# A change to a kernel

A Trainium2 kernel in Tile. Each change is traced through the code before it is run; then its result is given, and at the end why.

## The inputs

From the reference program:

~~~python
D_MODEL = 1024
BATCH = 1
SEQ = 2048
DEPTH = 2
N_MIXERS = 2
N_ATTN_LAYERS = (DEPTH + 1) // 2
N_REC_LAYERS = DEPTH // 2
HEAD_DIM = 64
N_HEADS = D_MODEL // HEAD_DIM
N_KV_HEADS = 2
GROUP = N_HEADS // N_KV_HEADS
ATTN_WIDTH = N_HEADS * HEAD_DIM
KV_WIDTH = N_KV_HEADS * HEAD_DIM
ATTN_IN = 2 * ATTN_WIDTH + 2 * KV_WIDTH
WINDOW = 128
ATTN_BLOCK = 128
ROPE_THETA = 500000.0
ROPE_DIM = HEAD_DIM // 4
REC_HEADS = 8
REC_KEY_DIM = 128
REC_VALUE_DIM = D_MODEL // REC_HEADS
FORGET_DIM = REC_HEADS * REC_KEY_DIM
REC_WIDTH = REC_HEADS * REC_VALUE_DIM
REC_IN = 2 * FORGET_DIM + 2 * REC_WIDTH
REC_CHUNK = 32
NORM_EPS = 1e-6
DEPTH_2 = 1
D_MIX = D_MODEL
GLA_HEADS = 4
GLA_DK = 64
GLA_DV = 128
GLA_KW = GLA_HEADS * GLA_DK
GLA_VW = GLA_HEADS * GLA_DV
GLA_GATE_RANK = 16
GLA_TAU = 16.0
GLA_CHUNK = 64
RWKV_HEAD = 64
RWKV_W = D_MIX - GLA_VW
RWKV_HEADS = RWKV_W // RWKV_HEAD
RWKV_DECAY_RANK = 64
RWKV_A_RANK = 64
RWKV_GN_EPS = 64e-5
GLA_IN = sum(GLA_SPLITS)
def setup_inputs(seed=0):
    out = dict(first_inputs(seed))
    for name, value in second_inputs(seed + 1).items():
        if name != "x":
            out[name + "_2"] = value
    return out
def setup_inputs(seed=0):
    import zlib
    import numpy as np
    out = dict(_drawn_inputs(seed))
    spreads = {}
    factors = {'attn_sinks': 5.612,
     'rec_gnorm_w': 3.957,
     'gla_gate_bias_2': 4.971,
     'gla_norm_w_2': 4.459,
     'rwkv_w_up_2': 4.257,
     'rwkv_a0_2': 6.77,
     'rwkv_k_k_2': 4.081,
     'rwkv_k_a_2': 3.382,
     'rwkv_ln_w_2': 4.76,
     'rwkv_ln_b_2': 22.312}
    for name, (base, spread) in spreads.items():
        noise = np.random.default_rng([zlib.crc32(name.encode()), seed]).standard_normal(out[name].shape)
        drawn = base * np.exp(spread * noise) if base else spread * noise
        out[name] = __import__('jax').numpy.asarray(drawn.astype(out[name].dtype))
    for name, factor in factors.items():
        out[name] = (out[name] * factor).astype(out[name].dtype)
    return out
~~~

## The kernel

This version passes the check below. Parts that the changes do not touch are left out, as marked.

~~~python
import math
from contextlib import ExitStack
import numpy as np
import concourse.bass as bass
import concourse.tile as tile
from concourse import mybir
from concourse._compat import with_exitstack
F32 = mybir.dt.float32
F32R = mybir.dt.float32r
BF16 = mybir.dt.bfloat16
I32 = mybir.dt.int32
AF = mybir.ActivationFunctionType
ALU = mybir.AluOpType
AX = mybir.AxisListType
PSUM = bass.MemoryType.PSUM
DRAM = bass.MemoryType.DRAM
P = 128
D = 1024
TQ = 512
MXB = 1
NK = D // P
EPS = 1e-6
GN_EPS = 64e-5
MASKED = -1e30
MAGIC = 12582912.0
EXPM05 = math.exp(-0.5)
def _two_pi_parts(n=5, bits=7):
    parts, rest = [], 2.0 * math.pi
    for _ in range(n - 1):
        step = 2.0 ** (math.floor(math.log2(rest)) - bits + 1)
        part = math.floor(rest / step) * step
        parts.append(part)
        rest -= part
    parts.append(rest)
    return parts
TWO_PI = _two_pi_parts()
def shape_constants():
# ... lines 38 to 52 left out
    lv[:, 0] = np.where(s == t, 0.5, 0.0)
    for n, m in enumerate((1, 2, 4, 8, 16)):
        pair = (s // (2 * m)) == (t // (2 * m))
        lv[:, n + 1] = pair & ((s // m) % 2 == 0) & ((t // m) % 2 == 1)
# ... lines 57 to 61 left out
    same = (i[:, None] // 64) == (i[None, :] // 64)
# ... lines 63 to 83 left out
def rec_stack(ctx: ExitStack, tc: tile.TileContext, A, out, T=2048, layers=(0, 1, 2)):
    nc = tc.nc
    NPH = T // TQ
    te, ve, se, ge, sy = nc.tensor, nc.vector, nc.scalar, nc.gpsimd, nc.sync
    cst = ctx.enter_context(tc.tile_pool(name="cst", bufs=1))
    pht = ctx.enter_context(tc.tile_pool(name="pht", bufs=1))
    pmg = ctx.enter_context(tc.tile_pool(name="pmg", bufs=8))
    pbc = ctx.enter_context(tc.tile_pool(name="pbc", bufs=2))
    prow = ctx.enter_context(tc.tile_pool(name="prow", bufs=2))
    pw = ctx.enter_context(tc.tile_pool(name="pw", bufs=2))
    mx = ctx.enter_context(tc.tile_pool(name="mx", bufs=MXB))
    sm = ctx.enter_context(tc.tile_pool(name="sm", bufs=4))
    st = ctx.enter_context(tc.tile_pool(name="st", bufs=1))
    psd = ctx.enter_context(tc.tile_pool(name="psd", bufs=2, space=PSUM))
    psm = ctx.enter_context(tc.tile_pool(name="psm", bufs=6, space=PSUM))
    drm = ctx.enter_context(tc.tile_pool(name="drm", bufs=1, space=DRAM))
    def const(name, shape, src, dt=F32):
        t = cst.tile(shape, dt, name=name)
        sy.dma_start(out=t, in_=src)
        return t
    def cload(name):
        return const(name, list(A["c_" + name].shape), A["c_" + name])
    ident = cload("ident")
    junk = cst.tile([P, D], BF16, name="junk")
    mhalf = cst.tile([P, 8], F32, name="mhalf")
    ge.memset(mhalf, -0.5)
    def col(name, src, n):
        return const(name, [P, n], src.rearrange("(k p) -> p k", p=P))
    def bcast(name, src, n):
        t = cst.tile([P, n], F32, name=name)
        sy.dma_start(out=t, in_=src.partition_broadcast(P))
        return t
    def ptile(name="ps"):
        return psm.tile([P, TQ], F32, tag="m", name=name)
    def rsqrt(dst, src, scale, eps, n):
        ve.tensor_scalar(dst, src, scale, eps, ALU.mult, ALU.add)
        ge.tensor_tensor(dst, dst, mhalf[:, :n], ALU.pow)
    def wload(pieces):
        wf = pw.tile([P, 4, 256], F32, tag="wf", bufs=2, name="wf")
        for psl, csl, src in pieces:
            sy.dma_start(out=wf[psl, :, csl], in_=src)
        hi = pw.tile([P, 4, 256], F32R, tag="wh", bufs=3, name="wh")
        lo = pw.tile([P, 4, 256], F32R, tag="wl", bufs=3, name="wl")
        se.copy(hi, wf)
        ge.tensor_tensor(lo, wf, hi.bitcast(F32), ALU.subtract)
        return hi, lo
    def whalf(w, half, c0):
        return wload([(slice(0, P), slice(0, 256), w[512 * half:512 * half + 512, c0:c0 + 256].rearrange("(k p) c -> p k c", p=P))])
    def wcols(w, c0):
        return [whalf(w, h, c0) for h in range(2)]
    def wtwo(w, c0, c1):
        return [wload([(slice(0, P), slice(P * j, P * j + P), w[512 * h:512 * h + 512, c:c + P].rearrange("(k p) c -> p k c", p=P))
                       for j, c in enumerate((c0, c1))]) for h in range(2)]
    TWO = [slice(0, P), slice(P, 2 * P)]
    def dense_ch(w, csl, hT):
        ps = psd.tile([P, TQ], F32, tag="d", name="psA")
        for k in range(NK):
            hi, lo = w[k // 4]
            xh, xl = hT[k]
            te.matmul(ps, lhsT=hi[:, k % 4, csl], rhs=xh, start=(k == 0), stop=False)
            te.matmul(ps, lhsT=hi[:, k % 4, csl], rhs=xl, start=False, stop=False)
            te.matmul(ps, lhsT=lo[:, k % 4, csl], rhs=xh, start=False, stop=(k == NK - 1))
        return ps
    def dense_tok(w, hT, j):
        ps = psd.tile([P, 2, 256], F32, tag="d", name="psB")
        nk = len(hT)
        for n in range(2):
            tok = slice(P * (2 * j + n), P * (2 * j + n) + P)
            for k in range(nk):
                hi, lo = w[k // 4]
                xh, xl = hT[k]
                te.matmul(ps[:, n], lhsT=xh[:, tok], rhs=hi[:, k % 4, :], start=(k == 0), stop=False)
                te.matmul(ps[:, n], lhsT=xh[:, tok], rhs=lo[:, k % 4, :], start=False, stop=False)
                te.matmul(ps[:, n], lhsT=xl[:, tok], rhs=hi[:, k % 4, :], start=False, stop=(k == nk - 1))
        return ps
    xs = {}
    def x_src(layer, i):
        if layer == layers[0]:
            return A["x"][0, P * i:P * i + P, :]
        return xs[layer, i]
    def x_dst(layer, i):
        if layer == layers[-1]:
            return out[0, P * i:P * i + P, :]
        t = drm.tile([P, D], F32, name=f"x{layer + 1}_{i}")
        xs[layer + 1, i] = t
        return t
    def bc_row(src, n=D, name="bc"):
        t = pbc.tile([P, n], F32, tag="bc", name=name)
        sy.dma_start(out=t, in_=src.partition_broadcast(P))
        return t
    def row_stat(x, name):
        ss = sm.tile([P, 1], F32, tag="ss", name="ss" + name)
        se.activation(out=junk, in_=x, func=AF.Square, accum_out=ss)
        rstd = sm.tile([P, 1], F32, tag="rstd", name="rstd" + name)
        rsqrt(rstd, ss, 1.0 / D, EPS, 1)
        return rstd
    def norm_in(layer, ph, wsrc):
        wb = bc_row(wsrc, name="prew")
        hi = pht.tile([P, NK, TQ], F32R, tag="hth", name="hth")
        lo = pht.tile([P, NK, TQ], F32R, tag="htl", name="htl")
        for n in range(4):
            r = prow.tile([P, D], F32, tag="x", bufs=2, name="xin")
            sy.dma_start(out=r, in_=x_src(layer, 4 * ph + n))
            rstd = row_stat(r, "i")
            ve.scalar_tensor_tensor(r, r, rstd, wb, ALU.mult, ALU.mult)
            for j in range(2):
                ps = ptile("psT").rearrange("p (k t) -> p k t", k=4)
                for k in range(4):
                    te.transpose(ps[:, k], r[:, P * (4 * j + k):P * (4 * j + k) + P], ident)
                h_ = hi[:, 4 * j:4 * j + 4, P * n:P * n + P]
                se.copy(h_, ps)
                ve.tensor_tensor(lo[:, 4 * j:4 * j + 4, P * n:P * n + P], ps, h_.bitcast(F32), ALU.subtract)
        return [(hi[:, k], lo[:, k]) for k in range(NK)]
    def merged_pair(src):
        hi = pmg.tile([P, TQ], F32R, tag="mg", name="mgh")
        lo = pmg.tile([P, TQ], F32R, tag="mg", name="mgl")
        se.copy(hi, src)
        ve.tensor_tensor(lo, src, hi.bitcast(F32), ALU.subtract)
        return hi, lo
    class OutProj:
        def __init__(self, layer, ph, wsrc, bias=None):
            self.layer, self.ph, self.wsrc, self.bias = layer, ph, wsrc, bias
            self.n = 0
        def half(self, mg):
            if self.n == 0:
                self.ys = [prow.tile([P, D], F32, tag="y", bufs=4, name="y") for _ in range(4)]
                bias = bc_row(self.bias, name="bout") if self.bias is not None else None
            for cb in range(4):
                csl = slice(256 * cb, 256 * cb + 256)
                w = [self.wsrc(self.n, csl)]
                for j in range(2):
                    ps = dense_tok(w, mg, j)
                    for n in range(2):
                        dst = self.ys[2 * j + n][:, csl]
                        if self.n:
                            ve.tensor_tensor(dst, ps[:, n], dst, ALU.add)
                        elif bias is not None:
                            ve.tensor_tensor(dst, ps[:, n], bias[:, csl], ALU.add)
                        else:
                            se.copy(dst, ps[:, n])
            self.n += 1
        def finish(self, post_w, final=False):
            layer, ph = self.layer, self.ph
            pb = bc_row(post_w, name="postw")
            for n in range(4):
                xr = prow.tile([P, D], F32, tag="x", bufs=2, name="xres")
                sy.dma_start(out=xr, in_=x_src(layer, 4 * ph + n))
                y = self.ys[n]
                if final:
                    ge.tensor_tensor(y, y, xr, ALU.add)
                rstd = row_stat(y, "o")
                ve.scalar_tensor_tensor(y, y, rstd, pb, ALU.mult, ALU.mult)
                if not final:
                    ge.tensor_tensor(y, y, xr, ALU.add)
                sy.dma_start(out=x_dst(layer, 4 * ph + n), in_=y)
    if 0 in layers:
        amask = cload("amask")
        rope_c = cload("rope")
        aw, awo = A["attn_w_in"][0], A["attn_w_out"][0]
        bq = cst.tile([P, 8], F32, name="bq")
        bz = cst.tile([P, 8], F32, name="bz")
        bkv = cst.tile([P, 2], F32, name="bkv")
        ab = A["attn_b_in"][0]
        for g in range(2):
            sy.dma_start(out=bq[64 * g:64 * g + 64, :], in_=ab[512 * g:512 * g + 512].rearrange("(p r) -> r p", r=64))
            sy.dma_start(out=bz[64 * g:64 * g + 64, :], in_=ab[1280 + 512 * g:1280 + 512 * g + 512].rearrange("(p r) -> r p", r=64))
        sy.dma_start(out=bkv, in_=ab[1024:1280].rearrange("(k p) -> p k", p=P))
        bzh = cst.tile([P, 8], F32, name="bzh")
        ve.tensor_scalar(bzh, bz, 0.5, None, ALU.mult)
        sink = cst.tile([P, 8, 2], F32, name="sink")
        for g in range(2):
            sy.dma_start(out=sink[:, :, g], in_=A["attn_sinks"][0, 8 * g:8 * g + 8].partition_broadcast(P))
    SWAP = [(i + 8 if i < 8 else i - 8) if i < 16 else i for i in range(32)]
    kv_prev = {}
    def rope_tables(ph):
        pi = mx.tile([P, TQ], I32, tag="a0", name="pi")
        sy.dma_start(out=pi, in_=A["positions"][0, TQ * ph:TQ * ph + TQ].partition_broadcast(P))
        ang = mx.tile([P, TQ], F32, tag="a3", name="ang")
        ve.tensor_copy(ang, pi)
        ve.tensor_scalar(ang, ang, rope_c[:, 0:1], None, ALU.mult)
        n = mx.tile([P, TQ], F32, tag="a2", name="nturn")
        ve.tensor_scalar(n, ang, 1.0 / (2.0 * math.pi), None, ALU.mult)
        ve.tensor_scalar(n, n, MAGIC, None, ALU.add)
        ve.tensor_scalar(n, n, MAGIC, None, ALU.subtract)
        for part in TWO_PI:
            ve.scalar_tensor_tensor(ang, n, -part, ang, ALU.mult, ALU.add)
        ve.tensor_scalar(ang, ang, 3.1415925, -3.1415925, ALU.min, ALU.max)
        ct = mx.tile([P, TQ], F32, tag="a7", name="ropec")
        sn = mx.tile([P, TQ], F32, tag="a1", name="ropes")
        se.activation(out=sn, in_=ang, func=AF.Sin)
        se.activation(out=ct, in_=ang, func=AF.Sin, scale=0.5)
        ve.tensor_scalar(sn, sn, rope_c[:, 1:2], None, ALU.mult)
        ve.tensor_tensor(ct, ct, ct, ALU.mult)
        ve.tensor_scalar(ct, ct, -2.0, 1.0, ALU.mult, ALU.add)
        return ct, sn
    def rope(dst, ps, bias, tabs):
        ct, sn = tabs
        raw = mx.tile([P, TQ], F32, tag="a3", name="qraw")
        se.activation(out=raw, in_=ps, func=AF.Identity, bias=bias)
        sh = mx.tile([P, TQ], F32, tag="a4", name="qsh")
        ve.stream_shuffle(sh, raw, SWAP)
        ge.tensor_tensor(sh, sh, sn, ALU.mult)
        ve.tensor_tensor(raw, raw, ct, ALU.mult)
        ve.tensor_tensor(dst, raw, sh, ALU.add)
    def w_pair(pr):
        return [wload([(slice(0, P), slice(P * j + 64 * g, P * j + 64 * g + 64),
                        aw[512 * h:512 * h + 512, c0:c0 + 64].rearrange("(k p) c -> p k c", p=P))
                       for j in range(2) for g in range(2) for c0 in [1280 * j + 512 * g + 64 * pr]]) for h in range(2)]
    def layer0(ph):
        hT = norm_in(0, ph, A["pre_norm_w"][0])
        tabs = rope_tables(ph)
        w = wcols(aw, 1024)
        if ph == 0:
            kv_prev["k"] = st.tile([P, P + TQ], F32, name="kT")
            kv_prev["v"] = st.tile([P, 5, P], F32, name="V0")
        kT, V = kv_prev["k"], kv_prev["v"]
        if ph:
            ve.tensor_copy(kT[:, :P], kT[:, TQ:])
            ve.tensor_copy(V[:, 0], V[:, 4])
        rope(kT[:, P:], dense_ch(w, slice(0, P), hT), bkv[:, 0:1], tabs)
        vT = mx.tile([P, TQ], F32, tag="a3", name="vT")
        se.activation(out=vT, in_=dense_ch(w, slice(P, 2 * P), hT), func=AF.Identity, bias=bkv[:, 1:2])
        ps = ptile("psV")
        for b in range(4):
            te.transpose(ps[:, P * b:P * b + P], vT[:, P * b:P * b + P], ident)
        se.copy(V[:, 1:].rearrange("p a b -> p (a b)"), ps)
        def wsrc(half, csl):
            return wload([(slice(64 * g, 64 * g + 64), slice(0, 256),
                           awo[512 * g + 256 * half:512 * g + 256 * half + 256, csl].rearrange("(k r) c -> r k c", r=64))
                          for g in range(2)])
        op = OutProj(0, ph, wsrc, A["attn_b_out"][0])
        for half in range(2):
            mg = []
            for pr in range(4 * half, 4 * half + 4):
                w = w_pair(pr)
                mg.append(attn_pair(ph, pr, w, hT, kT, V, tabs))
            op.half(mg)
        op.finish(A["post_norm_w"][0])
    def attn_pair(ph, pr, w, hT, kT, V, tabs):
        q = mx.tile([P, TQ], F32, tag="a5", name="q")
        rope(q, dense_ch(w, TWO[0], hT), bq[:, pr:pr + 1], tabs)
        S = [mx.tile([P, 2, 2, 2 * P], F32, tag=tag, name="S") for tag in ("v4", "g4")]
        m = sm.tile([P, 4, 2], F32, tag="mx", name="m")
        den = sm.tile([P, 4, 2], F32, tag="den", name="den")
        lead = [0 if (ph or b) else P for b in range(4)]
        for b2 in range(2):
            pss = [ptile("psS").rearrange("p (b k) -> p b k", b=2) for g in range(2)]
            for b in (2 * b2, 2 * b2 + 1):
                k0 = lead[b]
                for g in range(2):
                    te.matmul(pss[g][:, b % 2, k0:], lhsT=q[64 * g:64 * g + 64, P * b:P * b + P],
                              rhs=kT[64 * g:64 * g + 64, P * b + k0:P * b + 2 * P], start=True, stop=True)
            for b in (2 * b2, 2 * b2 + 1):
                k0 = lead[b]
                for g in range(2):
                    ve.tensor_tensor_reduce(out=S[b // 2][:, b % 2, g, k0:], in0=pss[g][:, b % 2, k0:], in1=amask[:, k0:], scale=0.125,
                                            scalar=sink[:, pr, g:g + 1], op0=ALU.add, op1=ALU.max, accum_out=m[:, b, g:g + 1])
        nm = sm.tile([P, 4, 2], F32, tag="nm", name="nm")
        ve.tensor_scalar(nm, m, -1.0, None, ALU.mult)
        es = sm.tile([P, 4, 2], F32, tag="es", name="es")
        ve.tensor_tensor(es, nm, sink[:, pr:pr + 1, :].to_broadcast([P, 4, 2]), ALU.add)
        se.activation(out=es, in_=es, func=AF.Exp)
        for b in range(4):
            for g in range(2):
                v = S[b // 2][:, b % 2, g, lead[b]:]
                se.activation(out=v, in_=v, func=AF.Exp, bias=nm[:, b, g:g + 1], accum_out=den[:, b, g:g + 1])
        ve.tensor_tensor(den, den, es, ALU.add)
        ve.reciprocal(den, den)
        po = ptile("psO")
        for b in range(4):
            k0 = lead[b]
            for g in range(2):
                ve.tensor_scalar(S[b // 2][:, b % 2, g, k0:], S[b // 2][:, b % 2, g, k0:], den[:, b, g:g + 1], None, ALU.mult)
            pt = ptile("psPT").rearrange("p (k g q) -> p k g q", k=2, g=2)
            kbs = [1] if k0 else [0, 1]
            for kb in kbs:
                for g in range(2):
                    te.transpose(pt[:, kb, g], S[b // 2][:, b % 2, g, P * kb:P * kb + P], ident)
            PT = mx.tile([P, 2, 2, P], F32, tag=f"a{2 + 4 * (b % 2)}", name="PT")
            if b % 2:
                se.copy(PT[:, kbs[0]:], pt[:, kbs[0]:])
            else:
                ve.tensor_copy(PT[:, kbs[0]:], pt[:, kbs[0]:])
            for kb in kbs:
                for g in range(2):
                    te.matmul(po[64 * g:64 * g + 64, P * b:P * b + P], lhsT=V[:, b + kb, 64 * g:64 * g + 64],
                              rhs=PT[:, kb, g], start=(kb == kbs[0]), stop=(kb == 1))
        psz = dense_ch(w, TWO[1], hT)
        tz = mx.tile([P, TQ], F32, tag="a0", name="tz")
        se.activation(out=tz, in_=psz, func=AF.Tanh, bias=bzh[:, pr:pr + 1], scale=0.5)
        ve.tensor_scalar(tz, tz, 0.5, 0.5, ALU.mult, ALU.add)
        ve.scalar_tensor_tensor(tz, psz, bz[:, pr:pr + 1], tz, ALU.add, ALU.mult)
        ve.tensor_tensor(tz, po, tz, ALU.mult)
        return merged_pair(tz)
    if 1 in layers:
        hmask = cload("hmask")
# ... lines 380 to 385 left out
        fs = cst.tile([P, 8], F32, name="fs")
        fb = cst.tile([P, 8], F32, name="fb")
        nfs = cst.tile([P, 8], F32, name="nfs")
        ve.tensor_tensor(l1, l1, l0, ALU.subtract)
        se.activation(out=fs, in_=l1, func=AF.Exp)
        se.activation(out=fb, in_=l1, func=AF.Exp, scale=-1.0)
        for t_ in (fs, fb):
            ve.tensor_scalar(t_, t_, 1.0, None, ALU.add)
            ve.reciprocal(t_, t_)
        ve.tensor_scalar(fs, fs, 0.5, None, ALU.mult)
        ve.tensor_tensor(fb, fb, fs, ALU.add)
        ve.tensor_scalar(nfs, fs, -1.0, None, ALU.mult)
    S1 = {}
    def layer1(ph):
        hT = norm_in(1, ph, A["pre_norm_w"][1])
        op = OutProj(1, ph, lambda half, csl: whalf(rwo, half, csl.start))
        mg = []
        for hp in range(4):
            wi = wcols(rw, 2048 + 256 * hp)
            V = mx.tile([P, 4, 256], F32, tag="v4", name="V1")
            for j in range(2):
                se.copy(V[:, 2 * j:2 * j + 2], dense_tok(wi, hT, j))
            heads = []
            for n in range(2):
                h = 2 * hp + n
                w = wtwo(rw, 1024 + P * h, P * h)
                psf = dense_ch(w, TWO[0], hT)
                s = mx.tile([P, TQ], F32, tag="a0", name="s")
                se.activation(out=s, in_=psf, func=AF.Tanh, scale=0.5)
                F = mx.tile([P, TQ], F32, tag="a1", name="F")
                KL = mx.tile([P, TQ], F32, tag="a2", name="KL")
                ve.tensor_scalar(F, s, fs[:, h:h + 1], fb[:, h:h + 1], ALU.mult, ALU.add)
                ve.tensor_scalar(KL, s, nfs[:, h:h + 1], fs[:, h:h + 1], ALU.mult, ALU.add)
                psq = dense_ch(w, TWO[1], hT)
                tq = mx.tile([P, TQ], F32, tag="a0", name="tq")
                se.activation(out=tq, in_=psq, func=AF.Tanh, scale=0.5)
                Q2 = mx.tile([P, TQ], F32, tag="a3", name="Q2")
                ve.scalar_tensor_tensor(Q2, tq, 1.0, psq, ALU.add, ALU.mult)
                QR = mx.tile([P, TQ], F32, tag="a4", name="QR")
                ve.scalar_tensor_tensor(QR, Q2, 0.5, F, ALU.mult, ALU.mult)
                heads.append(hgrn_head(ph, h, n, F, KL, Q2, QR, V))
            wz = wcols(rw, 3072 + 256 * hp)
            g = mx.tile([P, 4, 256], F32, tag="g4", bufs=1, name="g1")
            gate_tok(g, wz, hT, gw1)
            for n in range(2):
                po = heads[n]
                mt = mx.tile([P, 4, P], F32, tag="a5", name="mt")
                rstd = head_norm(po, 4, mt)
                for c in range(4):
                    ve.scalar_tensor_tensor(mt[:, c], po[:, c], rstd[:, c:c + 1], g[:, c, P * n:P * n + P], ALU.mult, ALU.mult)
                ps = ptile("psMT")
                for c in range(4):
                    te.transpose(ps[:, P * c:P * c + P], mt[:, c], ident)
                mg.append(merged_pair(ps))
            if hp % 2:
                op.half(mg)
                mg = []
        op.finish(A["post_norm_w"][1])
    def gate_tok(g, w, hT, gw, n=P):
        for j in range(2):
            ps = dense_tok(w, hT, j)
            tz = mx.tile([P, 2, 256], F32, tag="a0", name="tz1")
            se.activation(out=tz, in_=ps, func=AF.Tanh, scale=0.5)
            gv = g[:, 2 * j:2 * j + 2]
            ve.scalar_tensor_tensor(gv, tz, 1.0, ps, ALU.add, ALU.mult)
            if gw is not None:
                r = 512 // n
                ge.tensor_tensor(gv.rearrange("p a (b c) -> p (a b) c", c=n), gv.rearrange("p a (b c) -> p (a b) c", c=n),
                                 gw[:, None, :].to_broadcast([P, r, n]), ALU.mult)
    def hgrn_head(ph, h, n, F, KL, Q2, QR, V):
        psl = [ptile(f"psL{j}")[:, :384].rearrange("p (c l t) -> p c l t", c=2, l=6) for j in range(2)]
        def level(l, q):
            for c in range(4):
                for b in range(4):
                    sl = slice(P * c + 32 * b, P * c + 32 * b + 32)
                    te.matmul(psl[c // 2][32 * b:32 * b + 32, c % 2, l], lhsT=KL[:, sl], rhs=q[:, sl], start=True, stop=True)
        def blocks(t, m):
            return t.rearrange("p (n two m) -> p n two m", two=2, m=m)
        def grow(Tm, m, last=False):
            nb = TQ // (2 * m)
            tv = Tm.rearrange("p (n two) -> p n two", two=2)
            q = blocks(QR, m)[:, :, 1]
            ve.tensor_tensor(q, q, tv[:, :, 0:1].to_broadcast([P, nb, m]), ALU.mult)
            k = blocks(KL, m)[:, :, 0]
            ve.tensor_tensor(k, k, tv[:, :, 1:2].to_broadcast([P, nb, m]), ALU.mult)
            Tn = sm.tile([P, nb], F32, tag=f"T{m}", bufs=1, name=f"T{2 * m}")
            ge.tensor_tensor(Tn, tv[:, :, 0], tv[:, :, 1], ALU.mult)
            return Tn
# ... lines 474 to 488 left out
        dg = mx.tile([P, 4, 32], F32, tag="dg", name="dg")
        for j in range(2):
            lv = mx.tile([P, 2, 6, 32], F32, tag="a6", name="lv")
            ve.tensor_tensor(lv, psl[j], hmask[:, None].to_broadcast([P, 2, 6, 32]), ALU.mult)
            ve.tensor_reduce(out=dg[:, 2 * j:2 * j + 2], in_=lv.rearrange("p c l t -> p c t l"), axis=AX.X, op=ALU.add)
        AT = mx.tile([P, 4, P], F32, tag="a7", name="AT")
# ... lines 495 to 502 left out
        KT = mx.tile([P, 4, P], F32, tag="a3", name="KT")
# ... lines 504 to 509 left out
        for c in range(4):
            first = ph == 0 and c == 0
            te.matmul(po[:, c], lhsT=AT[:, c], rhs=V[:, c, vs], start=True, stop=first)
            if not first:
                te.matmul(po[:, c], lhsT=QR[:, P * c:P * c + P], rhs=S1[h], start=False, stop=True)
            if first:
                S1[h] = st.tile([P, P], F32, name=f"S1_{h}")
                ve.tensor_copy(S1[h], kv[:, c])
            else:
                ve.scalar_tensor_tensor(S1[h], S1[h], Tm[:, c:c + 1], kv[:, c], ALU.mult, ALU.add)
        return po
    def head_norm(po, n, junk):
        ss = sm.tile([P, n], F32, tag="hss", name="hss")
        for c in range(n):
            se.activation(out=junk[:, c], in_=po[:, c], func=AF.Square, accum_out=ss[:, c:c + 1])
        rstd = sm.tile([P, n], F32, tag="hrs", name="hrs")
        rsqrt(rstd, ss, 1.0 / P, EPS, n)
        return rstd
    if 2 in layers:
        w2, w2o = A["w_in_2"][0], A["w_out_2"][0]
        gmask, rmask, rlow = cload("gmask"), cload("rmask"), cload("rlow")
        off16, off32, bd16 = cload("off16"), cload("off32"), cload("bd16")
        ones64 = cload("ones64")
        scanm = cst.tile([P, TQ], BF16, name="scanm")
# ... lines 534 to 546 left out
        kah = cst.tile([P, 4], F32, name="kah")
        kab = cst.tile([P, 4], F32, name="kab")
        ve.tensor_scalar(kah, kac, 0.5, None, ALU.mult)
        ve.tensor_scalar(kab, kac, -0.5, 1.0, ALU.mult, ALU.add)
        wup = cst.tile([P, 512], F32, name="wup")
        sy.dma_start(out=wup[0:64], in_=A["rwkv_w_up_2"][0])
        sy.dma_start(out=wup[64:128], in_=A["rwkv_a_up_2"][0])
        rkc = col("rkc", A["rwkv_r_k_2"][0].rearrange("h r -> (h r)"), 4)
        lnw = col("lnw", A["rwkv_ln_w_2"][0], 4)
        lnb = col("lnb", A["rwkv_ln_b_2"][0], 4)
        carry = cst.tile([P, 13], F32, name="carry")
    S2 = {}
    S3 = {}
    def layer2(ph):
        hT = norm_in(2, ph, A["norm_w_2"][0])
        def mixed(name, ps, n, dst):
            u = mx.tile([P, TQ + 1], F32, tag="u", name="u")
            se.copy(u[:, 1:], ps)
            if ph:
                ge.tensor_copy(u[:, 0:1], carry[:, n:n + 1])
            else:
                ge.memset(u[:, 0:1], 0.0)
            ge.tensor_copy(carry[:, n:n + 1], u[:, TQ:])
            ge.tensor_tensor(dst, u[:, :TQ], u[:, 1:], ALU.subtract)
            ve.scalar_tensor_tensor(dst, dst, mu[:, n:n + 1], u[:, 1:], ALU.mult, ALU.add)
        op = OutProj(2, ph, lambda half, csl: whalf(w2o, half, csl.start))
        mg = []
        w = wtwo(w2, 1024, 3088)
        wa = mx.tile([P, TQ], F32, tag="wa", name="wa")
        mixed("wa", dense_ch(w, TWO[1], hT), 12, wa)
        se.activation(out=wa[0:64], in_=wa[0:64], func=AF.Tanh)
        psl = dense_ch(w, TWO[0], hT)
        glr = mx.tile([16, TQ], F32, tag="y", name="glr")
        se.copy(glr, psl[0:16])
        for gp in range(2):
            csl = slice(P * gp, P * gp + P)
            w = wtwo(w2, P * gp, 256 + P * gp)
            psg = ptile("psG")
            te.matmul(psg, lhsT=gup[:, csl], rhs=glr, start=True, stop=True)
            ab_ = mx.tile([P, TQ], F32, tag="a1", name="absu")
            se.activation(out=ab_, in_=psg, func=AF.Abs, bias=gbias[:, gp:gp + 1])
            se.activation(out=ab_, in_=ab_, func=AF.Exp, scale=-1.0)
            se.activation(out=ab_, in_=ab_, func=AF.Ln, bias=1.0)
            mn = mx.tile([P, TQ], F32, tag="a2", name="minu")
            ve.tensor_scalar(mn, psg, gbias[:, gp:gp + 1], 0.0, ALU.add, ALU.min)
            ve.tensor_tensor(mn, mn, ab_, ALU.subtract)
            b_ = mx.tile([P, TQ], F32, tag="a3", name="bcum")
            ve.tensor_tensor_scan(b_, scanm, mn, 0.0, op0=ALU.mult, op1=ALU.add)
            eb = mx.tile([P, TQ], F32, tag="a1", name="eb")
            en = mx.tile([P, TQ], F32, tag="a2", name="en")
            se.activation(out=eb, in_=b_, func=AF.Exp, scale=1.0 / 16.0)
            se.activation(out=en, in_=b_, func=AF.Exp, scale=-1.0 / 16.0)
            qi = mx.tile([P, TQ], F32, tag="a4", name="qi")
            ve.scalar_tensor_tensor(qi, dense_ch(w, TWO[0], hT), 0.125, eb, ALU.mult, ALU.mult)
            ki = mx.tile([P, TQ], F32, tag="a5", name="ki")
            ve.tensor_tensor(ki, dense_ch(w, TWO[1], hT), en, ALU.mult)
            dec = eb.rearrange("p (c t) -> p c t", t=64)[:, :, 63:64]
            ks = mx.tile([P, 8, 64], F32, tag="a6", name="ks")
            ve.tensor_tensor(ks, ki.rearrange("p (c t) -> p c t", t=64), dec.to_broadcast([P, 8, 64]), ALU.mult)
            wv = wcols(w2, 512 + 256 * gp)
            V = mx.tile([P, 4, 256], F32, tag="v4", name="V2")
            for j in range(2):
                se.copy(V[:, 2 * j:2 * j + 2], dense_tok(wv, hT, j))
            wg = wcols(w2, 1040 + 256 * gp)
            g = mx.tile([P, 4, 256], F32, tag="g4", bufs=1, name="g2")
            gate_tok(g, wg, hT, gw2)
# ... lines 613 to 616 left out
            kst = mx.tile([P, 4, P], F32, tag="a7", name="kst")
            se.copy(kst.rearrange("p a b -> p (a b)"), ps)
            AT = [mx.tile([P, 4, P], F32, tag=f"a{2 + n}", name="AT2") for n in range(2)]
# ... lines 620 to 632 left out
            for i in range(4):
                for n in range(2):
                    te.matmul(po[n][:, i], lhsT=AT[n][:, i], rhs=V[:, i, P * n:P * n + P], start=True, stop=True)
                for c in range(2):
                    t0 = P * i + 64 * c
                    if ph or i or c:
                        for n in range(2):
                            te.matmul(po[n][64 * c:64 * c + 64, i], lhsT=qi[64 * n:64 * n + 64, t0:t0 + 64],
                                      rhs=S2[gp][64 * n:64 * n + 64, :], start=False, stop=True, skip_group_check=True)
                        ve.scalar_tensor_tensor(S2[gp], S2[gp], dec[:, 2 * i + c], kv[c][:, i], ALU.mult, ALU.add)
                    else:
                        S2[gp] = st.tile([P, P], F32, name=f"S2_{gp}")
                        ve.tensor_copy(S2[gp], kv[c][:, i])
            for n in range(2):
                mt = mx.tile([P, 4, P], F32, tag="a6", name="mtg")
                rstd = head_norm(po[n], 4, mt)
                for i in range(4):
                    ve.scalar_tensor_tensor(mt[:, i], po[n][:, i], rstd[:, i:i + 1], g[:, i, P * n:P * n + P], ALU.mult, ALU.mult)
                ps = ptile("psMT2")
                for i in range(4):
                    te.transpose(ps[:, P * i:P * i + P], mt[:, i], ident)
                mg.append(merged_pair(ps))
        op.half(mg)
        mg = []
        for hp in range(4):
            mg.append(delta_pair(ph, hp, hT, mixed, wa))
        op.half(mg)
        op.finish(A["final_norm_w_2"], final=True)
    def delta_pair(ph, hp, hT, mixed, wa):
        csl = slice(P * hp, P * hp + P)
        def big(tag, name, shape=(P, TQ)):
            return mx.tile(list(shape), F32, tag=tag, name=name)
        zr = big("zr", "zr", (P, 2, TQ))
        r, k, v = zr[:, 1], big("r0", "k"), big("r1", "v")
        w = wtwo(w2, 1552 + P * hp, 2064 + P * hp)
        mixed(f"r{hp}", dense_ch(w, TWO[0], hT), hp, r)
        mixed(f"k{hp}", dense_ch(w, TWO[1], hT), 4 + hp, k)
        w = wtwo(w2, 2576 + P * hp, 3216 + P * hp)
        mixed(f"v{hp}", dense_ch(w, TWO[0], hT), 8 + hp, v)
        psg = dense_ch(w, TWO[1], hT)
        gate = big("rg", "gate")
        se.activation(out=gate, in_=psg, func=AF.Tanh, scale=0.5)
        ve.scalar_tensor_tensor(gate, gate, 1.0, psg, ALU.add, ALU.mult)
        ps = ptile("psW")
        te.matmul(ps, lhsT=wup[0:64, csl], rhs=wa[0:64], start=True, stop=True)
        z = zr[:, 0]
        se.activation(out=z, in_=ps, func=AF.Tanh, bias=w0h[:, hp:hp + 1], scale=0.5)
        ve.tensor_scalar(z, z, -0.5 * EXPM05, -0.5 * EXPM05, ALU.mult, ALU.add)
        wi = big("r2", "wi")
# ... lines 682 to 684 left out
        W = big("r3", "W")
        se.activation(out=W, in_=wi, func=AF.Exp)
        se.activation(out=wi, in_=wi, func=AF.Exp, scale=-1.0)
        ps = ptile("psAa")
        te.matmul(ps, lhsT=wup[64:128, csl], rhs=wa[64:128], start=True, stop=True)
        a = big("r4", "a")
        se.activation(out=a, in_=ps, func=AF.Tanh, bias=a0h[:, hp:hp + 1], scale=0.5)
        kk = big("r5", "kk")
        se.activation(out=kk, in_=k, func=AF.Copy, scale=kkc[:, hp:hp + 1])
        sq = big("r6", "sq")
        se.activation(out=sq, in_=kk, func=AF.Square)
# ... lines 696 to 698 left out
        rn2 = sm.tile([P, 4, 2], F32, tag="rn2", name="rn2")
        ve.tensor_scalar(rn2.rearrange("p i n -> p (i n)"), ps, 1e-24, None, ALU.max)
        ve.reciprocal(rn2, rn2)
        kf = big("r6", "kf")
        ve.tensor_scalar(kf, a, kah[:, hp:hp + 1], kab[:, hp:hp + 1], ALU.mult, ALU.add)
        ve.tensor_tensor(k, k, kf, ALU.mult)
        ve.tensor_scalar(a, a, 0.5, 0.5, ALU.mult, ALU.add)
        ve.scalar_tensor_tensor(z, kk, -1.0, z, ALU.mult, ALU.mult)
        rk_ = big("r6", "rk_")
        ve.scalar_tensor_tensor(rk_, r, rkc[:, hp:hp + 1], k, ALU.mult, ALU.mult)
        ve.tensor_tensor(r, r, W, ALU.mult)
        WC = sm.tile([P, 8, 1], F32, tag="WC", name="WC")
# ... lines 711 to 715 left out
        ve.tensor_tensor(kt, k, wi, ALU.mult)
        for e, src, dst in ((ge, bt, kk), (ve, kt, k)):
            e.tensor_tensor(dst.rearrange("p (c t) -> p c t", t=64), src.rearrange("p (c t) -> p c t", t=64),
                            WC.to_broadcast([P, 8, 64]), ALU.mult)
        M = big("r3", "M", (P, 4, 2, 64))
# ... lines 721 to 730 left out
        CH = 64 * 128 + 64
        md = drm.tile([8 * CH], F32, tag="md", bufs=2, name="md")
        for c in range(2):
            sy.dma_start(out=bass.AP(md.tensor, md.offset + c * CH, [[128, 64], [2 * CH, 4], [1, 128]]),
                         in_=M[64 * c:64 * c + 64].rearrange("p i h t -> p i (h t)"))
        Mb = big("Mb", "Mb", (64, 16, 16))
        for n in range(2):
            sy.dma_start(out=Mb[32 * n:32 * n + 32], in_=bass.AP(md.tensor, md.offset + 64 * n, [[16 * 128 + 16, 32], [128, 16], [1, 16]]))
        X, pr = big("X", "X", (64, 16, 16)), big("pr", "pr", (64, 16, 16))
        xf = X.rearrange("p j t -> p (j t)")
# ... lines 741 to 747 left out
        xd = drm.tile([2, 64 * 256], F32, tag="xd", bufs=2, name="xd")
        sy.dma_start(out=xd[0].rearrange("(p f) -> p f", p=64), in_=X.rearrange("p j t -> p (j t)"))
        sy.dma_start(out=xd[1].rearrange("(p f) -> p f", p=64), in_=Tt.rearrange("p j t -> p (j t)"))
        XT = big("XT", "XT", (P, 2, 8, 16))
        for j in range(2):
            sy.dma_start(out=XT[:, j], in_=xd[j].rearrange("(q p f) -> p q f", p=P, f=16))
        y = big("y", "y", (P, 4, P))
        for i in range(4):
            delta_tile(ph, hp, i, zr, bt, kt, kk, k, v, M, XT, WC, rn2, y)
        ps = ptile("psMT3")
        for i in range(4):
# ... lines 759 to 761 left out
        yc = big("r6", "yc")
        se.activation(out=yc, in_=ps, func=AF.Identity, bias=lnb[:, hp:hp + 1], scale=lnw[:, hp:hp + 1])
        ve.tensor_tensor(v, pb, v, ALU.mult)
        ge.tensor_tensor(yc, yc, v, ALU.add)
        ve.scalar_tensor_tensor(gate, yc, 0.5, gate, ALU.mult, ALU.mult)
        return merged_pair(gate)
    def delta_tile(ph, hp, i, zr, bt, kt, bh, kh, v, M, XT, WC, rn2, y):
        csl = slice(P * hp, P * hp + P)
        tok = slice(P * i, P * i + P)
        H2 = [slice(0, 64), slice(64, 128)]
        ps = ptile("psTk").rearrange("p (f c) -> p f c", f=4)
        for f, src in enumerate((zr[:, 0, tok], bh[:, tok], kh[:, tok], v[:, tok])):
            te.transpose(ps[:, f], src, ident)
        tk = mx.tile([P, 4, P], F32, tag="tk", name="tk")
        for n in range(2):
# ... lines 777 to 779 left out
        AK = mx.tile([P, 2, 2, P], F32, tag="AK", name="AK")
# ... lines 781 to 792 left out
        RB = mx.tile([P, 2, P], F32, tag="RB", name="RB")
        for n in range(2):
            ve.tensor_tensor(RB[:, n].rearrange("p (c t) -> p c t", c=2), pk[n][:, 2:3].to_broadcast([P, 2, 64]), rmask[:, 1], ALU.mult)
        X0 = mx.tile([P, 2, P], F32, tag="X0", name="X0")
        T0 = mx.tile([P, 2, P], F32, tag="T0", name="T0")
# ... lines 798 to 801 left out
        for l in range(2):
            Mo = mx.tile([P, 2, P], F32, tag="Mo", name="Mo")
# ... lines 804 to 808 left out
            U = mx.tile([P, 2, P], F32, tag="U", name="U")
# ... lines 810 to 813 left out
            nx = mx.tile([P, 2, P], F32, tag=("Xn", "X0")[l], name="Xn")
            ve.tensor_tensor(nx, px, cur, ALU.add)
            cur = nx
            if l == 0:
# ... lines 818 to 820 left out
                curT = mx.tile([P, 2, P], F32, tag="T0", name="Tn")
# ... lines 822 to 825 left out
        ZV = mx.tile([P, 2, 64], F32, tag="ZV", name="ZV")
# ... lines 827 to 831 left out
        G = mx.tile([P, P], F32, tag="G", name="G")
# ... lines 833 to 836 left out
        SA = mx.tile([P, 2, 64], F32, tag="SA", name="SA")
# ... lines 838 to 840 left out
        for c in range(2):
            t0 = P * i + 64 * c
            first = ph == 0 and i == 0 and c == 0
            if not first:
                S = S3[hp]
                for n in range(2):
                    te.matmul(ph_[n][H2[c]], lhsT=G[H2[n], H2[c]], rhs=S[H2[n]], start=False, stop=True, skip_group_check=True)
                for n in range(2):
                    te.matmul(pY[n][H2[c]], lhsT=zr[H2[n], 1, t0:t0 + 64], rhs=S[H2[n]], start=False, stop=True,
                              skip_group_check=True)
            for n in range(2):
                ve.tensor_copy(SA[H2[c], n], ph_[n][H2[c]])
            pS = ptile("psSt")[:, :64]
            for n in range(2):
                te.matmul(pS[H2[n]], lhsT=tk[H2[c], 2, H2[n]], rhs=vt[H2[c], H2[n]], start=True, stop=False)
            for n in range(2):
                te.matmul(pS[H2[n]], lhsT=tk[H2[c], 1, H2[n]], rhs=SA[H2[c], n], start=False, stop=True)
            if first:
                S3[hp] = st.tile([P, 64], F32, name=f"S3_{hp}")
                ve.tensor_copy(S3[hp], pS)
            else:
                ve.scalar_tensor_tensor(S, S, WC[:, 2 * i + c], pS, ALU.mult, ALU.add)
        mv = sm.tile([P, 2, 2], F32, tag="mv", name="mv")
        rstd = sm.tile([P, 2], F32, tag="grs", name="grs")
        for n in range(2):
            te.matmul(pY[n], lhsT=RB[:, n], rhs=SA[:, n], start=False, stop=True, skip_group_check=True)
            s6 = sm.tile([P, 6], F32, tag="s6", name="s6")
            ve.bn_stats(out=s6, in_=pY[n])
            ve.bn_aggr(out=mv[:, n], in_=s6)
        rsqrt(rstd, mv[:, :, 1], 1.0, GN_EPS, 2)
        for n in range(2):
            ve.tensor_scalar(y[:, i, H2[n]], pY[n], mv[:, n, 0:1], rstd[:, n:n + 1], ALU.subtract, ALU.mult)
    run = {0: layer0, 1: layer1, 2: layer2}
    order = sorted(((2 * n + ph, -n, ph, l) for n, l in enumerate(layers) for ph in range(NPH)))
    for _, _, ph, l in order:
        run[l](ph)
_INS = ["x", "positions", "pre_norm_w", "post_norm_w", "attn_w_in", "attn_b_in", "attn_sinks", "attn_w_out", "attn_b_out",
        "rec_w_in", "rec_lb_logits", "rec_gnorm_w", "rec_w_out", "norm_w_2", "w_in_2", "gla_gate_up_2", "gla_gate_bias_2",
        "gla_norm_w_2", "rwkv_mu_2", "rwkv_w0_2", "rwkv_w_up_2", "rwkv_a0_2", "rwkv_a_up_2", "rwkv_k_k_2", "rwkv_k_a_2",
        "rwkv_r_k_2", "rwkv_ln_w_2", "rwkv_ln_b_2", "w_out_2", "final_norm_w_2"]
def kernel(**inputs):
    import concourse.bacc as bacc
    from concourse.bass_utils import run_bass_kernel_spmd
    nc = bacc.Bacc("TRN2", target_bir_lowering=False, num_devices=1)
    arrays, args = {}, {}
    def add(key, name, a):
        a = np.ascontiguousarray(a)
        arrays[name] = a
        args[key] = nc.dram_tensor(name, a.shape, mybir.dt.from_np(a.dtype), kind="ExternalInput").ap()
# ... lines 890 to 893 left out
    out = nc.dram_tensor("out_0_dram", (1, 2048, D), F32, kind="ExternalOutput").ap()
# ... lines 895 to 899 left out
~~~

## The check

Each version is built for the chip and then run in the instruction-level simulator with its race detector on. The run must end, and the outputs must be finite and agree with the reference within bounds. A version can fail by a data race, a semaphore race, a deadlock, NaN or inf, wrong values, a read of memory that it has not written, or a refusal by the build. The simulator fills memory that was never written with NaN and refuses most reads of bytes that still belong to an earlier tile. Tile gives a tile its slot at its first write; tiles of one tag take their slots in the order in which the code first writes them, while other ready work may be reordered; a deadlock over slots is found when the kernel is built.

## Change 1, to the kernel above

~~~diff
--- before.py
+++ after.py
@@ -118,15 +118,19 @@
     def rsqrt(dst, src, scale, eps, n):
         ve.tensor_scalar(dst, src, scale, eps, ALU.mult, ALU.add)
         ge.tensor_tensor(dst, dst, mhalf[:, :n], ALU.pow)
-    def wload(pieces):
-        wf = pw.tile([P, 4, 256], F32, tag="wf", bufs=2, name="wf")
-        for psl, csl, src in pieces:
-            sy.dma_start(out=wf[psl, :, csl], in_=src)
+    def wload_tile():
+        return pw.tile([P, 4, 256], F32, tag="wf", bufs=2, name="wf")
+    def wsplit(wf):
         hi = pw.tile([P, 4, 256], F32R, tag="wh", bufs=3, name="wh")
         lo = pw.tile([P, 4, 256], F32R, tag="wl", bufs=3, name="wl")
         se.copy(hi, wf)
         ge.tensor_tensor(lo, wf, hi.bitcast(F32), ALU.subtract)
         return hi, lo
+    def wload(pieces):
+        wf = wload_tile()
+        for psl, csl, src in pieces:
+            sy.dma_start(out=wf[psl, :, csl], in_=src)
+        return wsplit(wf)
     def whalf(w, half, c0):
         return wload([(slice(0, P), slice(0, 256), w[512 * half:512 * half + 512, c0:c0 + 256].rearrange("(k p) c -> p k c", p=P))])
     def wcols(w, c0):
@@ -204,13 +208,13 @@
         def __init__(self, layer, ph, wsrc, bias=None):
             self.layer, self.ph, self.wsrc, self.bias = layer, ph, wsrc, bias
             self.n = 0
-        def half(self, mg):
+        def half(self, mg, rows):
             if self.n == 0:
                 self.ys = [prow.tile([P, D], F32, tag="y", bufs=4, name="y") for _ in range(4)]
                 bias = bc_row(self.bias, name="bout") if self.bias is not None else None
             for cb in range(4):
                 csl = slice(256 * cb, 256 * cb + 256)
-                w = [self.wsrc(self.n, csl)]
+                w = [self.wsrc(rows, csl)]
                 for j in range(2):
                     ps = dense_tok(w, mg, j)
                     for n in range(2):
@@ -289,8 +293,7 @@
         return [wload([(slice(0, P), slice(P * j + 64 * g, P * j + 64 * g + 64),
                         aw[512 * h:512 * h + 512, c0:c0 + 64].rearrange("(k p) c -> p k c", p=P))
                        for j in range(2) for g in range(2) for c0 in [1280 * j + 512 * g + 64 * pr]]) for h in range(2)]
-    def layer0(ph):
-        hT = norm_in(0, ph, A["pre_norm_w"][0])
+    def layer0(ph, hT):
         tabs = rope_tables(ph)
         w = wcols(aw, 1024)
         if ph == 0:
@@ -317,8 +320,9 @@
             for pr in range(4 * half, 4 * half + 4):
                 w = w_pair(pr)
                 mg.append(attn_pair(ph, pr, w, hT, kT, V, tabs))
-            op.half(mg)
-        op.finish(A["post_norm_w"][0])
+            if half == 0:
+                op.half(mg, 0)
+        return op, [(mg, 1)], A["post_norm_w"][0]
     def attn_pair(ph, pr, w, hT, kT, V, tabs):
         q = mx.tile([P, TQ], F32, tag="a5", name="q")
         rope(q, dense_ch(w, TWO[0], hT), bq[:, pr:pr + 1], tabs)
@@ -396,8 +400,7 @@
         ve.tensor_tensor(fb, fb, fs, ALU.add)
         ve.tensor_scalar(nfs, fs, -1.0, None, ALU.mult)
     S1 = {}
-    def layer1(ph):
-        hT = norm_in(1, ph, A["pre_norm_w"][1])
+    def layer1(ph, hT):
         op = OutProj(1, ph, lambda half, csl: whalf(rwo, half, csl.start))
         mg = []
         for hp in range(4):
@@ -437,14 +440,14 @@
                 for c in range(4):
                     te.transpose(ps[:, P * c:P * c + P], mt[:, c], ident)
                 mg.append(merged_pair(ps))
-            if hp % 2:
-                op.half(mg)
+            if hp == 1:
+                op.half(mg, 0)
                 mg = []
-        op.finish(A["post_norm_w"][1])
+        return op, [(mg, 1)], A["post_norm_w"][1]
     def gate_tok(g, w, hT, gw, n=P):
         for j in range(2):
             ps = dense_tok(w, hT, j)
-            tz = mx.tile([P, 2, 256], F32, tag="a0", name="tz1")
+            tz = mx.tile([P, 2, 256], F32, tag="a7", name="tz1")
             se.activation(out=tz, in_=ps, func=AF.Tanh, scale=0.5)
             gv = g[:, 2 * j:2 * j + 2]
             ve.scalar_tensor_tensor(gv, tz, 1.0, ps, ALU.add, ALU.mult)
@@ -557,8 +560,7 @@
         carry = cst.tile([P, 13], F32, name="carry")
     S2 = {}
     S3 = {}
-    def layer2(ph):
-        hT = norm_in(2, ph, A["norm_w_2"][0])
+    def layer2(ph, hT):
         def mixed(name, ps, n, dst):
             u = mx.tile([P, TQ + 1], F32, tag="u", name="u")
             se.copy(u[:, 1:], ps)
@@ -569,16 +571,22 @@
             ge.tensor_copy(carry[:, n:n + 1], u[:, TQ:])
             ge.tensor_tensor(dst, u[:, :TQ], u[:, 1:], ALU.subtract)
             ve.scalar_tensor_tensor(dst, dst, mu[:, n:n + 1], u[:, 1:], ALU.mult, ALU.add)
-        op = OutProj(2, ph, lambda half, csl: whalf(w2o, half, csl.start))
-        mg = []
+        def wsrc(half, csl):
+            t = wload_tile()
+            for j in range(2):
+                r0 = 512 * (1 - j) + 256 * half
+                sy.dma_start(out=t[:, 2 * j:2 * j + 2], in_=w2o[r0:r0 + 256, csl].rearrange("(k p) c -> p k c", p=P))
+            return wsplit(t)
+        op = OutProj(2, ph, wsrc)
         w = wtwo(w2, 1024, 3088)
         wa = mx.tile([P, TQ], F32, tag="wa", name="wa")
         mixed("wa", dense_ch(w, TWO[1], hT), 12, wa)
         se.activation(out=wa[0:64], in_=wa[0:64], func=AF.Tanh)
         psl = dense_ch(w, TWO[0], hT)
-        glr = mx.tile([16, TQ], F32, tag="y", name="glr")
+        glr = mx.tile([16, TQ], F32, tag="a0", name="glr")
         se.copy(glr, psl[0:16])
         for gp in range(2):
+            mg = [delta_pair(ph, 2 * gp + n, hT, mixed, wa) for n in range(2)]
             csl = slice(P * gp, P * gp + P)
             w = wtwo(w2, P * gp, 256 + P * gp)
             psg = ptile("psG")
@@ -652,12 +660,9 @@
                 for i in range(4):
                     te.transpose(ps[:, P * i:P * i + P], mt[:, i], ident)
                 mg.append(merged_pair(ps))
-        op.half(mg)
-        mg = []
-        for hp in range(4):
-            mg.append(delta_pair(ph, hp, hT, mixed, wa))
-        op.half(mg)
-        op.finish(A["final_norm_w_2"], final=True)
+            if gp == 0:
+                op.half(mg, 0)
+        return op, [(mg, 1)], A["final_norm_w_2"]
     def delta_pair(ph, hp, hT, mixed, wa):
         csl = slice(P * hp, P * hp + P)
         def big(tag, name, shape=(P, TQ)):
@@ -871,9 +876,21 @@
         for n in range(2):
             ve.tensor_scalar(y[:, i, H2[n]], pY[n], mv[:, n, 0:1], rstd[:, n:n + 1], ALU.subtract, ALU.mult)
     run = {0: layer0, 1: layer1, 2: layer2}
-    order = sorted(((2 * n + ph, -n, ph, l) for n, l in enumerate(layers) for ph in range(NPH)))
-    for _, _, ph, l in order:
-        run[l](ph)
+    norm_w = [A["pre_norm_w"][0], A["pre_norm_w"][1], A["norm_w_2"][0]]
+    order = [(l, ph) for _, _, ph, l in sorted((2 * n + ph, -n, ph, l) for n, l in enumerate(layers) for ph in range(NPH))]
+    hT = norm_in(*order[0], norm_w[order[0][0]])
+    for n, (l, ph) in enumerate(order):
+        op, halves, post_w = run[l](ph, hT)
+        if n + 1 < len(order) and order[n + 1] != (l + 1, ph):
+            hT = norm_in(*order[n + 1], norm_w[order[n + 1][0]])
+            early = True
+        else:
+            early = False
+        for mg, rows in halves:
+            op.half(mg, rows)
+        op.finish(post_w, final=l == layers[-1] and l == 2)
+        if n + 1 < len(order) and not early:
+            hT = norm_in(*order[n + 1], norm_w[order[n + 1][0]])
 _INS = ["x", "positions", "pre_norm_w", "post_norm_w", "attn_w_in", "attn_b_in", "attn_sinks", "attn_w_out", "attn_b_out",
         "rec_w_in", "rec_lb_logits", "rec_gnorm_w", "rec_w_out", "norm_w_2", "w_in_2", "gla_gate_up_2", "gla_gate_bias_2",
         "gla_norm_w_2", "rwkv_mu_2", "rwkv_w0_2", "rwkv_w_up_2", "rwkv_a0_2", "rwkv_a_up_2", "rwkv_k_k_2", "rwkv_k_a_2",
~~~

### Trace

1. Hunks in diff order.
 - `wload` is split into `wload_tile` (tag `wf`, bufs 2) and `wsplit` (tags `wh`, `wl`, bufs 3).
 - `half(mg, rows)` passes `rows` to `wsrc`; `self.n` still selects write or add.
 - `layer0`, `layer1` and `layer2` take `hT` and return `(op, [(mg, 1)], post_w)`. The first half is still issued inside each.
 - `gate_tok` moves `tz1` from tag `a0` to `a7`.
 - `layer2` gets its own `wsrc` with row blocks of 256, `glr` moves from tag `y` to `a0`, and two `delta_pair` calls now open each `gp` trip.
 - The driver issues the next `norm_in` before the second `half` and `finish`. It touches `hth`/`htl` (bufs 1), `x` (bufs 2), `bc` (bufs 2), the `sm` tags `ss` and `rstd` (bufs 4), `junk`, the DRAM tiles `x1_*` and `x2_*`, and psm.

2. `wload` split. The trace order is the same: the DMAs into `wf`, `se.copy(hi, wf)`, then the subtraction on `ge` from SBUF. Operands and engines are unchanged, so this hunk closes.

3. Do the rows of `w2o` match the new `mg` order?
 - For gp=0 the list is delta 0, delta 1, GLA 0, GLA 1. The old second half paired delta hp with rows 512+128·hp, and the old first half paired GLA head h with rows 128·h.
 - In the new `wsrc`, half=0, j=0 gives r0 = 512, so t[:,0:2] holds rows 512..767 (delta 0 and 1). With j=1, r0 = 0, so t[:,2:4] holds rows 0..255 (GLA 0 and 1).
 - For half=1, j=0 gives 768..1023 (delta 2 and 3) and j=1 gives 256..511 (GLA 2 and 3).
 - `dense_tok` runs k=0..3 with `w[k // 4]` = w[0], so chunk k meets `mg[k]`. Each DMA has [128, 2, 256] on both sides, and together they write all four chunks before `wsplit` reads them.

4. Layers 0 and 1.
 - In layer 0, half 0 issues rows 0 and half 1 leaves `mg` of pairs 4..7 with rows 1. `wsrc` then reads `512*g + 256*1`, as before.
 - In layer 1, `hp == 1` issues rows 0 and resets `mg`. Trips hp=2,3 append four pairs, returned with rows 1.
 - The driver call sees `self.n == 1`, so it adds onto `ys` that half 0 wrote. A repeated bias or an overwrite is excluded by `if self.n`.

5. Can `pmg` with 8 buffers deadlock? Each `merged_pair` takes two tiles, and four pairs fill eight. In layer 2, gp=0 takes 4 for the deltas and 4 for GLA, and `op.half(mg, 0)` reads them all before gp=1 writes its first. The last eight stay live over `norm_in`, which writes no `mg` tile, and are read by the driver's `half` before the next layer writes one. No ninth live tile appears.

6. Does the early `norm_in` read an x tile not yet produced?
 - The sorted order is (0,0),(0,1),(1,0),(0,2),(1,1),(0,3),(2,0),(1,2),(2,1),(1,3),(2,2),(2,3). No neighbour pair is (l,ph) followed by (l+1,ph), so the early branch is taken eleven times.
 - First trip: during (0,0) the next is (0,1), which reads the input `x`.
 - During (0,1) the next is (1,0), and `xs[1, 0..3]` came from the finish of (0,0), already issued.
 - Middle: during (0,3), (2,0) needs the finish of (1,0), done two steps earlier. During (1,2), (2,1) needs (1,1), which is done.
 - Late: during (1,3), (2,2) needs (1,2), and during (2,2), (2,3) needs (1,3); both are done.
 - Every `xs` key exists and its writing DMA is traced earlier, so the dependence is tracked. The Trainium skill's DMA page says DMAs are not ordered by queue and need a completion wait; the framework emits that wait from the recorded write to the DRAM tile.

7. Is `hT` overwritten while in use? `hth` and `htl` have one slot each. The new tile's first write is `se.copy(h_, ps)` in `norm_in`, traced after `run[l](ph, hT)`. That call contains every `dense_ch` and `dense_tok` on the old hT. The driver's `op.half` reads only `mg`, so no reader of the old tile comes after the new write and no slot cycle forms.

8. Other slots in `norm_in` before `half`/`finish`.
 - `ys` holds four `y` slots, and `norm_in` takes tag `x` only. Four `xin` tiles pass through two slots, each freed by its transposes.
 - `wb` takes one `bc` slot. Layer 0's `bias` is read only in half 0, so it is free, and `pb` takes the other slot.
 - `psT` uses psm after all layer PSUM tiles have had their last reads. The second half uses psd.

9. `tz1` on `a7`.
 - In layer 1, `AT` in `hgrn_head` has tag `a7`. The last printed read is `lhsT=AT[:, c]`, before `return po`, while `gate_tok` comes after both heads. The next AT follows the gate.
 - In layer 2, `kst` takes `a7` after `gate_tok`, and `tz1` is spent inside its own j trip. Two j trips rotate one slot in order. The size is 2 KiB per partition in each case.

10. `glr` on `a0`. It is written by `se.copy(glr, psl[0:16])` and read by `te.matmul(psg, ..., rhs=glr)` in gp=0 and gp=1, so it must survive GLA 0 and four delta pairs.
 - Printed tags in that span are `a1`..`a7`, `v4`, `g4`, `u`, `r0`..`r6`, `rg`, `zr`, `X`, `y` and the tile names of `delta_tile`. None is `a0` now that `tz1` has moved.
 - `y` in `delta_pair` would have met the old `glr` tag, and the move avoids that.
 - Parts of `layer2`, `delta_pair` and `delta_tile` are left out, so their tags cannot be confirmed.
 - The next `a0` writes are in another layer's run, or in the next `layer2`, after gp=1's matmul.

11. Delta pairs before GLA. `wa` has its own tag and is written before the loop; `wa[0:64]` has its Tanh before the first `delta_pair`. `carry` columns hp, 4+hp, 8+hp and 12 are each touched once per phase, read before written as before. `S3[hp]` is independent of `S2[gp]`. The GLA `w` is loaded after the deltas, so at most three `wh` slots are wanted at once. The old `w` has its last read in the `dense_ch` that fills `psl`, and `psl` at the glr copy, so psd is free for the deltas.

12. `finish` flags. `final=l == layers[-1] and l == 2` is true only for layer 2, matching the old call, and the returned post weights are the old ones. The hT for (0,0) is made before the loop, so its first read has a writer. Sums in the output projection are only regrouped, a rounding-level difference. The changed tags keep their sizes, so space does not grow.

13. Weighing. No printed line leads to a fault. The riskiest new access is the long-lived `glr` in `a0` across four delta pairs. It is closed in the printed code by `tag="a7"` in `gate_tok`, with a small remainder in the omitted lines. The next riskiest is the early read of `xs`, closed by the order list in step 6. The forecast is that the version should pass.

Verdict before the run: it passes the check (chance of passing: 88 in 100).

### Result

The version passed the check.

## Why change 1 passed

A near version deadlocked:

~~~text
DeadlockException: Deadlock detected!
Tile X_25783 (needed by I-25785, InstMemset from kernel.py::735) is waiting for a slot of tag 'X' (without tag= or offset=, a tile's tag is its name) of pool 'mx' (bufs=1); all of that tag's slots are held by X_25024.
Tile mgh_19879 (needed by I-19881, InstTensorCopy from kernel.py::200) is waiting for a slot of tag 'mg' of pool 'pmg' (bufs=8); all of that tag's slots are held by mgh_17200, mgh_17956, mgh_18712, mgh_19468, mgl_17201, mgl_17957, mgl_18713, mgl_19469.
[cut]
~~~

From that version to this one (the hunks that bear on the fault; 2 others are left out):

~~~diff
--- before.py
+++ after.py
@@ -568,5 +572,11 @@
             ge.tensor_tensor(dst, u[:, :TQ], u[:, 1:], ALU.subtract)
             ve.scalar_tensor_tensor(dst, dst, mu[:, n:n + 1], u[:, 1:], ALU.mult, ALU.add)
-        op = OutProj(2, ph, lambda half, csl: whalf(w2o, half, csl.start))
+        def wsrc(half, csl):
+            t = wload_tile()
+            for j in range(2):
+                r0 = 512 * (1 - j) + 256 * half
+                sy.dma_start(out=t[:, 2 * j:2 * j + 2], in_=w2o[r0:r0 + 256, csl].rearrange("(k p) c -> p k c", p=P))
+            return wsplit(t)
+        op = OutProj(2, ph, wsrc)
         w = wtwo(w2, 1024, 3088)
         wa = mx.tile([P, TQ], F32, tag="wa", name="wa")
@@ -576,7 +586,6 @@
         glr = mx.tile([16, TQ], F32, tag="a0", name="glr")
         se.copy(glr, psl[0:16])
-        mgd = [delta_pair(ph, hp, hT, mixed, wa) for hp in range(4)]
-        mg = []
         for gp in range(2):
+            mg = [delta_pair(ph, 2 * gp + n, hT, mixed, wa) for n in range(2)]
             csl = slice(P * gp, P * gp + P)
             w = wtwo(w2, P * gp, 256 + P * gp)
@@ -652,5 +661,7 @@
                     te.transpose(ps[:, P * i:P * i + P], mt[:, i], ident)
                 mg.append(merged_pair(ps))
-        return op, [(mg, 0), (mgd, 1)], A["final_norm_w_2"]
+            if gp == 0:
+                op.half(mg, 0)
+        return op, [(mg, 1)], A["final_norm_w_2"]
     def delta_pair(ph, hp, hT, mixed, wa):
         csl = slice(P * hp, P * hp + P)
~~~

The place most likely to break was pool `pmg`, with `bufs=8`. Each `merged_pair` takes two `mg` tiles, so four pairs fill the pool.

In the near version, `mgd = [delta_pair(...) for hp in range(4)]` filled all eight slots. Their last reader, the half returned as `(mgd, 1)`, came after `(mg, 0)`, and that one needed every GLA pair. The first GLA `merged_pair` therefore asked for a ninth tile. The message says this: `mgh_19879` waits for tag `mg`, held by four `mgh` and four `mgl` tiles. That those eight are the four delta pairs is read from the code. The wait of `X_25783` on `X_25024` carries later ids and is likely a consequence; the cut message does not show the link.

Here each `gp` trip makes two delta pairs and two GLA pairs, 4 + 4 = 8 tiles. `if gp == 0: op.half(mg, 0)` reads the first eight before the code makes the next trip's tiles. The last eight are read by the driver's `op.half(mg, rows)` before another layer writes `mg`.

The new `wsrc` keeps the values right: with `r0 = 512 * (1 - j) + 256 * half`, half 0 loads rows 512..767 and 0..255, and half 1 loads 768..1023 and 256..511, in `mg` order.

The deciding rule comes from the code's slot count and the message.

The trace in hindsight. Step 5 decided it by counting eight live tiles and placing their readers before a ninth; step 3 closed the row order.

Step 6 is false in "done two steps earlier". The order has (1,0) at index 2 and (0,3) at index 5, so the finish of (1,0) came three steps earlier; its conclusion stands.

Step 10's list, "Printed tags in that span are", omits `Mb`, `pr` and `XT`. None is `a0`, so the conclusion stands. That step also rested on left-out lines.

Step 13 ranked `glr` as the riskiest access, yet the near version already had `glr` on `a0`, and its message names `mg` and `X`. The pass settles the doubt about hidden `a0` uses for the simulator; a chip run is not run.

To carry over. When a change reorders producers whose tiles wait for a later consumer, count the live tiles of the tag against `bufs` at each first write, and recheck that the weight rows follow the new list order.
